# A change to a kernel

A Trainium2 kernel in raw Bass. Each change is traced through the code before it is run; then its result is given, and at the end why.

## The inputs

From the reference program:

~~~python
D_MODEL = 1024
BATCH = 1
SEQ = 256
DEPTH = 2
GRID_W = 64
N_MEM = 256
HEAD_DIM = 64
NORM_EPS = 1e-6
MEM_HEADS = 4
MEM_DIM = MEM_HEADS * HEAD_DIM
MIX_DIM = D_MODEL - MEM_DIM
NA_HEADS = MIX_DIM // HEAD_DIM
NA_WIN_H = 8
NA_WIN_W = 16
NA_QBLK_W = 16
NA_KBLK_W = NA_QBLK_W + NA_WIN_W
NA_IN = 3 * MIX_DIM + MEM_DIM
GLA_HEADS = 4
GLA_DK = MIX_DIM // 2 // GLA_HEADS
GLA_DV = MIX_DIM // GLA_HEADS
GLA_GATE_RANK = 16
GLA_TAU = 16.0
GLA_CHUNK = 64
GLA_IN = 2 * GLA_HEADS * GLA_DK + 2 * MIX_DIM + 2 * GLA_GATE_RANK + MEM_DIM
N_GROUPS = 4
EXPERTS_PER_GROUP = 8
N_EXPERTS = N_GROUPS * EXPERTS_PER_GROUP
TOP_K = 2
EXPERT_FF = 512
MOE_BLOCK = 256
N_NA_LAYERS = (DEPTH + 1) // 2
N_GLA_LAYERS = DEPTH // 2
kernel_name = "hybrid_na_gla_hmoe_encoder"
_drawn_inputs = setup_inputs
def setup_inputs(seed: int = 0) -> dict:
    key = jax.random.key(seed)
    ks = jax.random.split(key, 21)
    nrm = lambda k, shape, s: jax.random.normal(k, shape, jnp.float32) * s
    D = D_MODEL
    return {
        "x": nrm(ks[0], (BATCH, SEQ, D), 1.0),
        "mem": nrm(ks[1], (BATCH, N_MEM, D), 1.0),
        "mem_norm": 1.0 + nrm(ks[2], (D,), 0.02),
        "final_norm": 1.0 + nrm(ks[3], (D,), 0.02),
        "norm_mix": 1.0 + nrm(ks[4], (DEPTH, D), 0.02),
        "norm_ffn": 1.0 + nrm(ks[5], (DEPTH, D), 0.02),
        "w_mem_kv": nrm(ks[6], (DEPTH, D, 2 * MEM_DIM), D ** -0.5),
        "w_out": nrm(ks[7], (DEPTH, D, D), D ** -0.5),
        "na_w_in": nrm(ks[8], (N_NA_LAYERS, D, NA_IN), D ** -0.5),
        "na_rpb": nrm(ks[9], (N_NA_LAYERS, NA_HEADS, 2 * NA_WIN_H - 1, 2 * NA_WIN_W - 1), 0.1),
        "gla_w_in": nrm(ks[10], (N_GLA_LAYERS, D, GLA_IN), D ** -0.5),
        "gla_gate_up": nrm(ks[11], (N_GLA_LAYERS, 2, GLA_GATE_RANK, GLA_HEADS * GLA_DK), GLA_GATE_RANK ** -0.5),
        "gla_gate_bias": nrm(ks[12], (N_GLA_LAYERS, 2, GLA_HEADS * GLA_DK), 0.1),
        "gla_out_norm": 1.0 + nrm(ks[13], (N_GLA_LAYERS, GLA_DV), 0.02),
        "moe_w_group": nrm(ks[14], (DEPTH, D, N_GROUPS), D ** -0.5),
        "moe_b_group": nrm(ks[15], (DEPTH, N_GROUPS), 0.01),
        "moe_w_router": nrm(ks[16], (DEPTH, D, N_EXPERTS), D ** -0.5),
        "moe_b_router": nrm(ks[17], (DEPTH, N_EXPERTS), 0.01),
        "moe_w1": nrm(ks[18], (DEPTH, N_EXPERTS, D, EXPERT_FF), D ** -0.5),
        "moe_w3": nrm(ks[19], (DEPTH, N_EXPERTS, D, EXPERT_FF), D ** -0.5),
        "moe_w2": nrm(ks[20], (DEPTH, N_EXPERTS, EXPERT_FF, D), EXPERT_FF ** -0.5),
    }
def setup_inputs(seed=0):
    import zlib
    import numpy as np
    out = dict(_drawn_inputs(seed))
    spreads = {}
    factors = {'mem_norm': 8.0,
     'final_norm': 27.043,
     'moe_b_group': 29.672,
     'na_rpb': 4.206,
     'gla_gate_up': 4.6,
     'gla_gate_bias': 8.0,
     'gla_out_norm': 31.44,
     'moe_b_router': 8.0,
     'norm_ffn': 2.672}
    for name, (base, spread) in spreads.items():
        noise = np.random.default_rng([zlib.crc32(name.encode()), seed]).standard_normal(out[name].shape)
        drawn = base * np.exp(spread * noise) if base else spread * noise
        out[name] = __import__('jax').numpy.asarray(drawn.astype(out[name].dtype))
    for name, factor in factors.items():
        out[name] = (out[name] * factor).astype(out[name].dtype)
    return out
~~~

## The kernel

This version passes the check below. Parts that the changes do not touch are left out, as marked.

~~~python
from contextlib import ExitStack
import concourse.bass as bass
from concourse import mybir
F32 = mybir.dt.float32
I32 = mybir.dt.int32
ALU = mybir.AluOpType
ACT = mybir.ActivationFunctionType
AX_X = mybir.AxisListType.X
P = 128
D = 1024
T = 256
TT = T // P
KC = D // P
EPS = 1e-6
GRID = 64
DH = 64
MIX = 768
NPAIR = 6
MPAIR = 2
RPB_H, RPB_W = 15, 31
NA_DR = 6
HG, DK, DV, CH = 4, 96, 192, 64
# ... lines 23 to 28 left out
NQ = NE // E4
SELS = 2 * NQ + 2
FILLS = 12
SLOT = 4096
# ... lines 33 to 40 left out
C_ID, C_ONE, C_TRI, C_IOTA, C_IOTAM, C_THR, C_NAM, C_MF, C_MB = 0, 128, 256, 384, 416, 448, 456, 520, 584
# ... lines 42 to 46 left out
N1 = NPAIR + MPAIR
# ... lines 48 to 68 left out
def build(nc, x, mem, mem_norm, final_norm, norm_mix, norm_ffn, w_mem_kv, w_out, na_w_in, na_rpb, gla_w_in,
          gla_gate_up, gla_gate_bias, gla_out_norm, moe_w_group, moe_b_group, moe_w_router, moe_b_router,
          moe_w1, moe_w3, moe_w2, consts, out):
    with ExitStack() as ctx:
        def sb(name, shape, dt=F32):
            return ctx.enter_context(nc.sbuf_tensor(name, shape, dt))
        def sem(name):
            return ctx.enter_context(nc.semaphore(name))
# ... lines 77 to 81 left out
        gbias = sb("gbias", [DK, 2, HG])
        xres = sb("xres", [P, TT, D])
        xs = sb("xs", [P, TT, D])
        st = sb("st", [P, 96])
        scrap = sb("scrap", [P, 2])
        st_dec = sb("st_dec", [DK, 2, HG * NCH])
# ... lines 88 to 90 left out
        work = sb("work", [P, 4096])
        tail = sb("tail", [P, 2048])
        def cut(base, off, *dims, parts=P):
            n = 1
            for v in dims:
                n *= v
            assert off + n <= base.shape[1]
            v = base[0:parts, off:off + n]
            if len(dims) == 1:
                return v
            names = "abcde"[:len(dims)]
            return v.rearrange(f"p ({' '.join(names)}) -> p {' '.join(names)}",
                               **{names[i]: dims[i] for i in range(1, len(dims))})
        ps = ctx.enter_context(nc.psum_tensor("ps", [P, 8, 512], F32))
        ident = cst[:, C_ID:C_ID + P]
# ... lines 106 to 112 left out
        qk = cut(work, 0, 2, 2, T)
        mqT0 = cut(work, 1024, MPAIR, T)
        prob0 = cut(work, 1536, 2, TT, T)
        kTm0 = cut(work, 2560, MPAIR, T)
        vm0 = cut(work, 3072, TT, MPAIR * P)
        rbc0 = cut(work, 3584, T)
        diag0 = cut(work, 3840, TT, P)
        zeros = cut(work, 0, 512)
        pT0 = xs[:, 0, :].rearrange("p (h a k) -> p h a k", h=2, a=TT)
        memT = cut(tail, 0, KC, T)
        hT1, mixT1 = cut(ring, 5 * SLOT, KC, T), cut(ring, 5 * SLOT + 2048, KC, T)
        ki = cut(ring, 7 * SLOT, 2, HG * T, parts=DK)
        qs = cut(ring, 7 * SLOT + 2048, 2, HG * T, parts=DK)
        v1 = cut(ring, 8 * SLOT, TT, MIX)
        g1 = cut(ring, 8 * SLOT + 1536, TT, MIX)
        kT = cut(ring, 8 * SLOT + 3072, HG, T, parts=DK)
        pT1 = cut(ring, 8 * SLOT + 3072, 2, TT, T)
        amask = cut(ring, 8 * SLOT + 3072, 2, HG, TT, CH)
        bcum = cut(work, 0, 2, HG * T, parts=DK)
        qi = cut(work, 2048, 2, HG * T, parts=DK)
        kTm1 = cut(ring, 10 * SLOT, MPAIR, T)
        vm1 = cut(ring, 10 * SLOT + 512, TT, MPAIR * P)
        qT = cut(ring, 10 * SLOT + 1024, HG, T, parts=DK)
        asum = cut(ring, 10 * SLOT + 2048, HG, TT, CH)
        state = [[cut(work, (3 * d + i) * HG * DV, HG, DV, parts=DK) for i in range(3 - d)] for d in range(2)]
        state[1].append(cut(ring, 10 * SLOT + 2560, HG, DV, parts=DK))
        gnorm = cut(ring, 10 * SLOT + 3328, DV)
        gup = cut(ring, 10 * SLOT + 3520, 2 * DK)
        ks = cut(tail, 0, 2, HG * T, parts=DK)
        sig1 = cut(tail, 0, TT, MIX)
        mqT1 = mixT1[:, 6:8, :]
        prob1 = mixT1[:, 0:4, :].rearrange("p (h a) k -> p h a k", h=2)
# ... lines 145 to 152 stand in the diff
        wtok = cut(work, 80, TT, NE + E4)
        sel = cut(work, 160, TT, E4, CAP)
        selw = cut(work, 416, TT, E4, CAP)
        selwT = cut(work, 672, TT, P)
        xsel = cut(work, 928, KC, P)
        sg = cut(work, 1952, FF)
        act = cut(work, 2464, FF)
        actT = cut(work, 2976, FF // P, P)
        yb = cut(work, 928, D)
        xrow = cut(work, 1952, D)
        lg = cut(work, 3488, TT, NG + NE)
        t4a = cut(work, 3576, TT, NG)
        goh = cut(work, 3584, TT, NG)
        gpen = cut(work, 3592, TT, NG)
        me = cut(work, 3600, TT, NE)
        oh1 = cut(work, 3664, TT, NE)
        oh2 = cut(work, 3728, TT, NE)
        t32a = cut(work, 3792, TT, NE)
        t32b = cut(work, 3856, TT, NE)
        msk = cut(work, 3920, TT, NE)
        sc = cut(work, 3984, 16, TT)
        cmp8 = cut(work, 4016, 8)
        ntmp = cut(work, 4024, 2)
        pposx = cut(work, 3576, TT, NE + E4)
        mem_tokens = cut(ring, 9 * SLOT + 2048, TT, D)
        fin = cut(ring, 5 * SLOT, TT, D)
# ... lines 179 to 195 left out
        ring_used = sem("ring_used")
        dchain = sem("dve_chain")
        sp_spare = sem("sp_spare")
        fin_ready, fin_first = sem("final_scale_and_second_half"), sem("final_first_half")
        h_sq = sem("first_half_squares_and_variance")
        next_round = sem("next_round")
        n_sq = sem("squares")
        n_sd = sem("deviation")
        n_xs = sem("scaled")
        n_tr = sem("transposed")
        n_hT = sem("normed")
        kv_mm = sem("memkv_mm")
        kv_cp = sem("memkv_cp")
        v_mm = sem("v_mm")
        v_cp = sem("v_cp")
        mq_cp = sem("mq_cp")
        qk_mm, qk_cp = sem("qk_mm"), sem("qk_cp")
        at_sc = sem("scores")
        at_mx = sem("negmax")
        at_ex = sem("exps")
        at_p = sem("probs")
        at_tr = sem("probsT_mm")
        at_pT = sem("probsT")
        at_o = sem("pv_mm")
        at_oT = sem("mixT")
        s_mask = sem("rpb_masked")
        res = [sem(f"mixed{i}") for i in range(2)]
# ... lines 223 to 230 stand in the diff
        d_b, d_mid, d_last = sem("b_cum"), sem("b_minus_mid"), sem("last_minus_b")
        e_done = sem("decay_exps")
        q_in, k_in, q_st, k_st = sem("q_intra"), sem("k_intra"), sem("q_state"), sem("k_state")
        kst_mm, kst_cp = sem("k_stateT_mm"), sem("k_stateT")
        a_mm, a_cp = sem("a_mm"), sem("a_masked")
        u_mm, u_st = sem("u_mm"), sem("state_ready")
        o_mm, o_sq, o_var, o_sd, o_mix = sem("o_mm"), sem("o_squares"), sem("o_variance"), sem("o_dev"), sem("o_mix")
        m_tr, m_cp = sem("mix_tr"), sem("mix_cp")
        resets = sem("scan_resets")
        pick_half = sem("first_group_first_half_picked")
        wo_half = sem("wout_last_half")
        n_trh = sem("transposed_half")
        n_half = sem("normed_half")
        sel_a0 = sem("first_group_tile0_selected")
        rt_mm = sem("logits")
        rt_d = sem("exp_in")
        rt_e = sem("exp_out")
        rt_m = sem("routed")
        rt_p = sem("positions")
        rt_n = sem("rounds")
        again = [sem(f"positions_kept_and_last_group_selected_again{i}") for i in range(2)]
        half_in = [sem(f"third_slice_half{i % 2}_in{i // 2}") for i in range(4)]
        class Quads:
            def __init__(self, tag):
                self.sel_ready = sem(f"sel_ready_{tag}")
# ... lines 256 to 271 left out
        B1 = PRE0 + NQ * FILLS + 1
        PRE1 = B1 + 10
# ... lines 274 to 294 left out
        rw1 = region(6, 0, 288, KC)
        qkw1 = [[region(3, (3 * t + j) * P * KC, P, KC) if 3 * t + j < 4 else region(9, (3 * t + j - 4) * P * KC, P, KC)
# ... lines 297 to 318 left out
        landed_qk1 = [(ring_in[3], count[3] + 16 * 8), (ring_in[9], count[9] + 16 * 4)]
# ... lines 320 to 326 left out
        free1 = {3: (ring_used, B1 + 3), 9: (ring_used, B1 + 3), 0: (v_mm, 1 + 2 * TT), 1: (ring_used, B1 + 8),
                 2: (ring_used, B1 + 8), 7: (ring_used, B1 + 8), 10: (m_tr, 1), 8: (m_tr, 2), 4: (ring_used, PRE1), 6: (ring_used, PRE1 - 1),
# ... lines 329 to 357 left out
        def small_loads():
            loads = [(gcol[:, 3, :], norm_mix[1].rearrange("(p k) -> p k", k=KC))]
            for l in range(2):
                loads += [(gcol[:, 2 + 2 * l, :], norm_ffn[l].rearrange("(p k) -> p k", k=KC)),
                          (wlog[:, l, :, 0:NG], moe_w_group[l].rearrange("(p k) n -> p k n", k=KC)),
                          (wlog[:, l, :, NG:NG + NE], moe_w_router[l].rearrange("(p k) n -> p k n", k=KC)),
                          (rbias[:, l, 0:NG], moe_b_group[l:l + 1, :].to_broadcast([P, NG])),
                          (rbias[:, l, NG:NG + NE], moe_b_router[l:l + 1, :].to_broadcast([P, NE]))]
            assert SMALL == 16 * (len(loads) + 2)
            return loads
        def gate_loads():
            return [(gnorm, gla_out_norm[0:1, :].to_broadcast([P, DV]))] + [
                (gup[32 * h + 16 * d:32 * h + 16 * d + 16, d * DK:(d + 1) * DK], gla_gate_up[0, d][:, h * DK:(h + 1) * DK])
                for d in range(2) for h in range(HG)]
        block = ctx.enter_context(nc.Block())
        @block.sync
        def _(sp):
# ... lines 375 to 382 left out
            def load(rn, slot, l, g, f, sliced):
# ... lines 384 to 388 left out
                else:
                    dst = slot_view(slot).unsqueeze(1)
# ... lines 391 to 458 left out
            sp.dma_start(rw1, rows(win1, 3 * MIX, 3 * MIX + 288)).then_inc(ring_in[6], 16)
            sp.wait_ge(ring_used, max(last_use(3), last_use(9)))
            for t in range(2):
                for j in range(3):
                    slot = 3 if 3 * t + j < 4 else 9
                    for c0, w0, n in ((0, j * DK, DK), (DK, 3 * DK + 32 * j, 32)):
                        sp.dma_start(qkw1[t][j][:, :, c0:c0 + n],
                                     rows(win1, t * HG * DK + w0, t * HG * DK + w0 + n)).then_inc(ring_in[slot], 16)
# ... lines 467 to 471 left out
            sp.wait_ge(ring_used, B1 + 1)
# ... lines 473 to 479 left out
        def _(pool):
# ... lines 481 to 483 left out
            nc.gpsimd.tensor_tensor(memT, memT, rbc0.unsqueeze(1).to_broadcast([P, KC, T]), ALU.mult).then_inc(s_memT, 1)
            pool.wait_ge(s_rpb, 16 * 2 * NA_DR)
            rows_of = rpbt.rearrange("p h i c -> p (h i) c")
            nc.gpsimd.tensor_tensor(rows_of, rows_of, cst[:, C_NAM:C_NAM + GRID].unsqueeze(1).to_broadcast(
# ... lines 488 to 497 left out
        def _(pe):
            def arrived(a):
                pe.wait_ge(*a)
            def keep_warm(n, bank):
                for _ in range(n):
                    pe.matmul(ps[:, bank, :], ident, cst[:, 0:512], start=True, stop=True)
            def transpose_tile(i, src, a, bank):
                for k in range(KC):
                    t = pe.transpose(ps[:, bank + k // 4, (k % 4) * P:(k % 4) * P + P], src[:, a, k::KC], ident)
# ... lines 507 to 513 left out
            def mem_kv(l):
                w = kvw[l]
                if l == 0:
                    arrived(landed_kv0)
# ... lines 518 to 521 left out
                for m in range(MPAIR):
# ... lines 523 to 551 left out
            def probs_T(n, prob):
                pe.wait_ge(at_p, n + 1)
                for h in range(2):
                    for a in range(TT):
                        for kt in range(TT):
                            t = pe.transpose(ps[:, 4 + h, kt * T + a * P:kt * T + a * P + P],
                                             prob[:, h, a, kt * P:(kt + 1) * P], ident)
# ... lines 559 to 580 left out
            def logits(l, a):
                pe.wait_ge(s_small, SMALL)
                for k in range(KC):
                    if a == 1 and k == 0:
                        pe.wait_ge(n_half, l + 1)
                    elif k == 0 or (a == 1 and k == 4):
                        pe.wait_ge(n_hT, TT * (2 * l + 2) + a + 1)
# ... lines 588 to 621 left out
            def quad(rn, l, c, pick_count, pair, n0, sel_count, sliced=()):
# ... lines 623 to 627 left out
                else:
# ... lines 629 to 634 left out
                    for k in range(KC):
                        t = pe.transpose(ps[:, k // 4, (k % 4) * P:(k % 4) * P + P], xrow[:, k * P:(k + 1) * P], ident)
# ... lines 637 to 641 left out
                def up(m, k, e, w):
                    return pe.matmul(ps[32 * e:32 * e + 32, 4 + m, :], xsel[:, k, 32 * e:32 * e + 32], w,
                                     start=k == 0, stop=k == KC - 1, tile_position=(0, 32 * e))
                def down(j, half, e, w):
                    return pe.matmul(ps[32 * e:32 * e + 32, 6 + half, :], actT[:, j, 32 * e:32 * e + 32], w,
                                     start=j == 0, stop=j == 3, tile_position=(0, 32 * e))
# ... lines 648 to 668 left out
                for a in range(TT):
                    t = pe.transpose(ps[:, 2, a * P:(a + 1) * P], selw[:, a].rearrange("p e s -> p (e s)"), ident)
                t.then_inc(rn.sig.selT_mm, 1)
                pe.wait_ge(rn.sig.act_ready, c + 1)
                for j in range(4):
                    t = pe.transpose(ps[:, 3, j * P:(j + 1) * P], act[:, j::4], ident)
# ... lines 675 to 745 left out
            pe.wait_ge(n_hT, TT)
            mem_kv(0)
            pe.wait_ge(n_hT, TT * 2)
            arrived(landed_v)
            for m in range(MPAIR):
# ... lines 751 to 757 left out
            for m in range(MPAIR):
# ... lines 759 to 768 left out
            for p in range(NPAIR):
                n = MPAIR + p
                if p % 2 == 0:
                    arrived(landed_qk[p // 2])
                if p >= 2:
                    pe.wait_ge(qk_cp, 2 * (p - 1))
                for t_ in range(2):
                    for k in range(KC):
                        t = pe.matmul(ps[:, p % 2, t_ * T:(t_ + 1) * T], qkw[p][t_][:, k, :], hT0[:, k, :],
# ... lines 778 to 785 left out
                scores(0, n, qk[:, p % 2, 0, :], qk[:, p % 2, 1, :])
                if p >= 1:
                    pe.wait_ge(at_oT, n - 1)
                    weighted(n - 1, pT0, v_na(p - 1))
            arrived(landed_wo0[0])
            arrived(landed_wo0[1])
            pe.wait_ge(at_oT, N1 - 2)
            out_proj(0, 0, (6, 7, 0, 1, 2, 3), 5)
            probs_T(N1 - 1, prob0)
            pe.wait_ge(at_oT, N1 - 1)
            out_proj(0, 0, (4,), 5)
            weighted(N1 - 1, pT0, v_na(NPAIR - 1))
            out_proj(0, 1, (0,), 5, 0)
            pe.wait_ge(at_oT, N1)
            out_proj(0, 0, (5,), 5).then_inc(ring_used, 2)
            out_proj(0, 1, (1,), 5, 0)
            pe.wait_ge(res[0], 1)
            transpose_tile(2, xres, 0, NBANK[2][0])
            out_proj(0, 1, (2, 3), 5, 0).then_inc(ring_used, 1)
            logits(0, 0)
            out_proj(0, 1, (6, 7), 5, 0)
            positions0(0)
            out_proj(0, 1, (4,), 5, 0)
            out_last(0)
            route(0)
            experts(0)
# ... lines 812 to 842 stand in the diff
                for h in range(HG):
# ... lines 844 to 854 stand in the diff
            for i in range(2 * TT):
                if i >= 2:
                    pe.wait_ge(v_cp, TT + i - 1)
                token_rows(1, vw1, 0, i // 2, i % 2, i % 2).then_inc(v_mm, 1)
            pe.wait_ge(gq_cp, 4 * 3)
            probs_T(N1, prob1)
            scores(1, N1 + 1, mqT1[:, 1, :], kTm[1][:, 1, :])
            weighted(N1, pT1, v_mem(1, 0))
            pe.wait_ge(k_st, 2)
            pe.wait_ge(v_cp, 3 * TT)
            for d in range(2):
                for a in range(TT):
                    if (d, a) == (1, 1):
                        pe.wait_ge(at_oT, N1 + 1)
                    for h in range(HG):
                        t = pe.transpose(ps[:, KSTB[2 * d + a], h * DK:(h + 1) * DK],
                                         ks[:, d, h * T + a * P:h * T + a * P + P], ident[0:DK, 0:DK])
                    t.then_inc(kst_mm, 1)
            def out_gate(i):
                if i >= 2:
                    pe.wait_ge(g_cp, i - 1)
                t = token_rows(1, gw1, 0, i // 2, i % 2, i % 2)
                t.then_inc(g_mm, 1)
            def update(step):
                if step >= 1:
                    pe.wait_ge(u_st, 2 * step)
                for h in range(HG):
# ... lines 882 to 888 left out
            arrived(landed_gw)
# ... lines 890 to 893 left out
            def within(d):
                for h in range(HG):
# ... lines 896 to 942 left out
            arrived(landed_wo1[0])
            arrived(landed_wo1[1])
            def mix_columns(a):
                pe.wait_ge(o_mix, a + 1)
                for c in range(6):
                    t = pe.transpose(ps[:, (6, 0)[a] + c // 4, (c % 4) * P:(c % 4) * P + P], g1[:, a, c * P:(c + 1) * P],
                                     ident)
# ... lines 950 to 969 left out
        def _(act_e):
# ... lines 971 to 975 left out
            def norm(i):
                src = norm_src(i)
                for a in range(TT):
                    if i in (2, 4):
                        act_e.wait_ge(res[i // 2 - 1], (1, 3)[a])
                    nc.scalar.activation(xs[:, a, :], src[:, a, :], ACT.Square,
                                         accum_out=st[:, 2 * i + a:2 * i + a + 1]).then_inc(n_sq, 1)
                    act_e.wait_ge(n_sq, TT * i + a + 1)
                    nc.scalar.activation(st[:, 24 + 2 * i + a:25 + 2 * i + a], st[:, 2 * i + a:2 * i + a + 1], ACT.Sqrt,
                                         bias=eps[:, 0:1], scale=1.0 / D).then_inc(n_sd, 1)
            def copy_kv(l):
                if l == 0:
                    act_e.wait_ge(s_rbc0, 1)
                    nc.scalar.copy(rbc0, ps[:, 3, 0:T]).then_inc(s_rbc0, 1)
                    act_e.wait_ge(ring_used, 1)
                    for a in range(TT):
                        nc.scalar.mul(vm0[:, a, :], ps[:, KVB[0] + 1, a * 256:a * 256 + 256], st[:, 48 + a:49 + a]).then_inc(kv_cp, 1)
                    return
                act_e.wait_ge(kv_mm, l + 1)
                nc.scalar.copy(kTm[l].rearrange("p m t -> p (m t)"), ps[:, KVB[l], :]).then_inc(kv_cp, 1)
                act_e.wait_ge(ring_used, main[0].used(0, KV_AT * FILLS + 1))
                nc.scalar.copy(vm[l].rearrange("p a n -> p (a n)"), ps[:, KVB[l] + 1, :]).then_inc(kv_cp, 1)
            def exps(l, n, prob, raw):
                act_e.wait_ge(at_mx, n + 1)
                for h in range(2):
                    for a in range(TT):
# ... lines 1002 to 1008 stand in the diff
                nc.scalar.copy(pT.rearrange("p h a k -> p (h a k)"),
                               ps[:, 4:6, :].rearrange("p b n -> p (b n)")).then_inc(at_pT, 1)
            def by_row(t):
                return t.rearrange("p (r c) -> p r c", c=GRID)
            def copy_o(l, n, c):
                act_e.wait_ge(at_o, n + 1)
                if c < NPAIR:
                    nc.scalar.copy(by_row(mixTs[l][:, c, :]), by_row(ps[:, 6, 0:T])[:, :, ::-1]).then_inc(at_oT, 1)
                else:
                    nc.scalar.copy(mixTs[l][:, c, :], ps[:, 6, 0:T]).then_inc(at_oT, 1)
            def route(l):
                act_e.wait_ge(rt_d, 2 * l + 1)
                nc.scalar.activation(t4a, t4a, ACT.Exp).then_inc(rt_e, 1)
                act_e.wait_ge(rt_d, 2 * l + 2)
                nc.scalar.activation(sc[:, 6, :], sc[:, 5, :], ACT.Exp).then_inc(rt_e, 1)
            def first_halves(l):
                i = 3 + 2 * l
                for a in range(TT):
                    act_e.wait_ge(first.added, (l * NQ + NQ - 1) * 4 + 1 + a)
                    nc.scalar.activation(xs[:, a, 0:512], xres[:, a, 0:512], ACT.Square,
                                         accum_out=st[:, 12 + 2 * i + a:13 + 2 * i + a]).then_inc(h_sq, 1)
                for a in range(TT):
                    act_e.wait_ge(h_sq, 4 * l + a + 1)
                    nc.scalar.activation(st[:, 76 + 2 * i + a:77 + 2 * i + a], st[:, 12 + 2 * i + a:13 + 2 * i + a],
                                         ACT.Identity, bias=eps[:, 0:1], scale=1.0 / D).then_inc(h_sq, 1)
# ... lines 1034 to 1070 left out
            def second_halves(l):
                i = 3 + 2 * l
                for a in range(TT):
                    act_e.wait_ge(first.added, (l * NQ + NQ - 1) * 4 + 3 + a)
                    nc.scalar.activation(xs[:, a, 512:D], xres[:, a, 512:D], ACT.Square,
                                         accum_out=st[:, 2 * i + a:2 * i + a + 1]).then_inc(n_sq, 1)
                    act_e.wait_ge(n_sq, TT * i + a + 1)
                    act_e.wait_ge(h_sq, 4 * l + 3 + a)
                    nc.scalar.activation(st[:, 24 + 2 * i + a:25 + 2 * i + a], st[:, 2 * i + a:2 * i + a + 1], ACT.Sqrt,
                                         bias=st[:, 76 + 2 * i + a:77 + 2 * i + a], scale=1.0 / D).then_inc(n_sd, 1)
# ... lines 1081 to 1090 left out
            for m in range(MPAIR):
                exps(0, m, prob0, True)
                if m == 0:
                    act_e.wait_ge(v_mm, 1)
                else:
                    act_e.wait_ge(ring_used, 3)
                nc.scalar.copy(v0[:, m, :].rearrange("p (b n) -> p b n", b=2), ps[:, 0:2, 0:384]).then_inc(v_cp, 1)
                copy_pT(0, m, pT0)
                if m == 0:
                    copy_o(0, 0, 6)
            for p in range(NPAIR):
                n = MPAIR + p
                if p % 2 == 0:
                    act_e.wait_ge(qk_mm, p // 2 + 1)
                else:
                    act_e.wait_ge(ring_used, 3 + (p + 1) // 2)
                nc.scalar.copy(by_row(qk[:, p % 2, 0, :]), by_row(ps[:, p % 2, 0:T])[:, :, ::-1]).then_inc(qk_cp, 1)
                nc.scalar.copy(qk[:, p % 2, 1, :], ps[:, p % 2, T:2 * T]).then_inc(qk_cp, 1)
                if p >= 1:
                    copy_pT(0, n - 1, pT0)
                copy_o(0, n - 1, p - 1 if p >= 1 else 7)
                exps(0, n, prob0, False)
            copy_pT(0, N1 - 1, pT0)
            copy_o(0, N1 - 1, NPAIR - 1)
            table(ACT.Sqrt)
            norm(2)
            route(0)
            experts(0)
# ... lines 1119 to 1132 stand in the diff
            act_e.wait_ge(l_ex, 1)
            nc.scalar.activation(ki, ki, ACT.Ln, bias=1.0).then_inc(l_ln, 1)
            def copy_qk(j):
                if j < 2:
                    act_e.wait_ge(gq_mm, j + 1)
                else:
                    act_e.wait_ge(ring_used, B1 + 3)
                for dst, src in ((slice(0, DK), slice(0, DK)), (slice(32 * j, 32 * j + 32), slice(DK, P))):
                    h = j if dst.start == 0 and dst.stop == DK else HG - 1
                    nc.scalar.mul(qT[dst, h, :], ps[src, 4 + j, 0:T], DK ** -0.5).then_inc(gq_cp, 1)
                    nc.scalar.copy(kT[dst, h, :], ps[src, 4 + j, T:2 * T]).then_inc(gq_cp, 1)
            copy_qk(0)
            copy_qk(1)
            act_e.wait_ge(d_b, 2)
            nc.scalar.activation(qs, bcum, ACT.Exp, scale=1 / 16).then_inc(e_done, 1)
            act_e.wait_ge(d_mid, 2)
            nc.scalar.activation(ki, qi, ACT.Exp, scale=-1 / 16).then_inc(e_done, 1)
            act_e.wait_ge(e_done, 2)
            nc.scalar.activation(qi, qi, ACT.Exp, scale=1 / 16).then_inc(e_done, 1)
            act_e.wait_ge(d_last, 2)
            nc.scalar.activation(ks, ks, ACT.Exp, scale=1 / 16).then_inc(e_done, 1)
            copy_qk(2)
            for i in range(2 * TT):
                act_e.wait_ge(v_mm, i + 2)
                nc.scalar.mul(v1[:, i // 2, (i % 2) * 384:(i % 2) * 384 + 384], ps[:, i % 2, 0:384],
                              tok_v[:, i // 2:i // 2 + 1]).then_inc(v_cp, 1)
# ... lines 1159 to 1162 left out
            for i in range(4):
                act_e.wait_ge(kst_mm, i + 1)
                nc.scalar.copy(ksT[:, i // 2, i % 2].rearrange("p h c -> p (h c)"),
                               ps[:, KSTB[i], 0:HG * DK]).then_inc(kst_cp, 1)
            def copy_gate(i):
                act_e.wait_ge(g_mm, i + 1)
                nc.scalar.mul(g1[:, i // 2, (i % 2) * 384:(i % 2) * 384 + 384], ps[:, i % 2, 0:384],
                              tok_r[:, i // 2:i // 2 + 1]).then_inc(g_cp, 1)
# ... lines 1171 to 1182 left out
            for a in range(TT):
                if a == 0:
                    act_e.wait_ge(o_mm, 1)
                else:
                    act_e.wait_ge(ring_used, B1 + 8)
                for h in range(HG):
                    i = HG * a + h
                    nc.scalar.activation(sqj[:, i * DV:(i + 1) * DV], ps[:, OB[a] + h // 2, (h % 2) * DV:(h % 2 + 1) * DV],
                                         ACT.Square, accum_out=st[:, 64 + i:65 + i]).then_inc(o_sq, 1)
                act_e.wait_ge(o_var, a + 1)
                nc.scalar.activation(st[:, 80 + HG * a:84 + HG * a], st[:, 72 + HG * a:76 + HG * a], ACT.Sqrt).then_inc(o_sd, 1)
# ... lines 1194 to 1200 left out
            act_e.dma_start(fnorm, final_norm.rearrange("(o d) -> o d", o=1).to_broadcast([P, D])).then_inc(s_fn, 16)
            experts(1)
            second_halves(1)
            for a in range(TT):
                act_e.wait_ge(fin_ready, 2 * a + 1)
                nc.scalar.mul(fin[:, a, 0:512], fin[:, a, 0:512], st[:, 58 + a:59 + a]).then_inc(fin_first, 1)
# ... lines 1207 to 1211 left out
        def _(dve):
            V = nc.vector
            cnt = [0]
            def link(ins):
                cnt[0] += 1
                ins.then_inc(dchain, 1)
                dve.wait_ge(dchain, cnt[0])
            def norm_scale(i):
                dve.wait_ge(n_sd, TT * (i + 1))
                link(V.reciprocal(st[:, 48 + 2 * i:50 + 2 * i], st[:, 24 + 2 * i:26 + 2 * i]))
                return st[:, 48 + 2 * i:50 + 2 * i]
            def tile_scale(i, a):
                dve.wait_ge(n_sd, TT * i + a + 1)
                r = st[:, 48 + 2 * i + a:49 + 2 * i + a]
                link(V.reciprocal(r, st[:, 24 + 2 * i + a:25 + 2 * i + a]))
                return r
            def columns(i, a, hdst):
                dve.wait_ge(n_tr, TT * i + a + 1)
                b = NBANK[i][a]
                V.tensor_tensor(hdst[:, :, a * P:(a + 1) * P],
                                ps[:, b:b + 2, :].rearrange("p b (k t) -> p (b k) t", t=P),
                                gcol[:, i, :].unsqueeze(2).to_broadcast([P, KC, P]), ALU.mult).then_inc(n_hT, 1)
            def scale_tokens(i, dst):
                for a in range(TT):
                    V.tensor_scalar(dst[:, a, :], norm_src(i)[:, a, :], tile_scale(i, a), None, ALU.mult).then_inc(n_xs, 1)
            def softmax_max(l, n, prob, raw):
                dve.wait_ge(at_sc, n + 1)
# ... lines 1239 to 1245 stand in the diff
                        bias = rpbt[:, 2 * (n - MPAIR) + h, 2 - 2 * a:6 - 2 * a, :].rearrange("p r c -> p (r c)")
                        link(V.scalar_tensor_tensor(prob[:, h, a, :], ps[:, 2 + h, a * T:(a + 1) * T], DH ** -0.5, bias,
                                                    ALU.mult, ALU.add))
                link(V.tensor_reduce(st[:, 36:40].rearrange("p (h a) -> p h a", h=2), prob, AX_X, ALU.max))
                V.tensor_scalar(st[:, 40:44], st[:, 36:40], -1.0, None, ALU.mult).then_inc(at_mx, 1)
            def softmax_div(l, n, prob):
                dve.wait_ge(at_ex, 4 * (n + 1))
                link(V.reciprocal(st[:, 60:64], st[:, 44:48]))
                V.tensor_tensor(prob.rearrange("p h a k -> p (h a) k"), prob.rearrange("p h a k -> p (h a) k"),
                                st[:, 60:64].unsqueeze(2).to_broadcast([P, 4, T]), ALU.mult).then_inc(at_p, 1)
            def choose(l, a, rms):
                vals, lgg, lge = lg[:, a, :], lg[:, a, 0:NG], lg[:, a, NG:NG + NE]
                top_g, top1, top2, at = (sc[:, j, a:a + 1] for j in (0, 3, 4, 15))
                dve.wait_ge(rt_mm, 2 * l + a + 1)
                link(V.scalar_tensor_tensor(vals, ps[:, LGB[l], a * 64:a * 64 + NG + NE], rms, rbias[:, l, :],
                                            ALU.mult, ALU.add))
                link(V.tensor_reduce(top_g, lgg, AX_X, ALU.max))
                link(V.scalar_tensor_tensor(gpen[:, a, :], lgg, top_g, iotam[:, 0:NG], ALU.is_equal, ALU.mult))
                link(V.tensor_reduce(at, gpen[:, a, :], AX_X, ALU.min))
                link(V.tensor_scalar(gpen[:, a, :], iotam[:, 0:NG], at, -BIG, ALU.not_equal, ALU.mult))
                link(V.tensor_tensor(me[:, a, :].rearrange("p (g e) -> p g e", g=NG), lge.rearrange("p (g e) -> p g e", g=NG),
                                     gpen[:, a, :].unsqueeze(2).to_broadcast([P, NG, EG]), ALU.add))
                link(V.tensor_reduce(top1, me[:, a, :], AX_X, ALU.max))
                link(V.scalar_tensor_tensor(t32a[:, a, :], me[:, a, :], top1, iotam[:, 0:NE], ALU.is_equal, ALU.mult))
                link(V.tensor_reduce(at, t32a[:, a, :], AX_X, ALU.min))
# ... lines 1271 to 1276 left out
            def place(l, a, done):
# ... lines 1278 to 1281 left out
                V.tensor_tensor(sel[:, a], iota.unsqueeze(1).to_broadcast([P, E4, CAP]),
                                ppos[:, a, 0:E4].unsqueeze(2).to_broadcast([P, E4, CAP]), ALU.is_equal).then_inc(done, 1)
# ... lines 1284 to 1287 left out
            def add_and_route(l):
# ... lines 1289 to 1309 left out
                for half in range(2):
# ... lines 1311 to 1314 left out
                    V.tensor_tensor(hTs[l][:, 4 * half:4 * half + 4, P:2 * P],
                                    ps[:, NBANK[i][1] + half, :].rearrange("p (k t) -> p k t", t=P),
                                    gcol[:, i, 4 * half:4 * half + 4].unsqueeze(2).to_broadcast([P, 4, P]),
                                    ALU.mult).then_inc((n_half, n_hT)[half], 1)
# ... lines 1319 to 1322 left out
            def gates(l):
                V.tensor_tensor(t4a, lg[:, :, 0:NG], sc[:, 0, :].unsqueeze(2).to_broadcast([P, TT, NG]),
# ... lines 1325 to 1334 left out
                link(V.tensor_tensor(t32a, oh1, sc[:, 9, :].unsqueeze(2).to_broadcast([P, TT, NE]), ALU.mult))
                link(V.tensor_tensor(t32b, oh2, sc[:, 10, :].unsqueeze(2).to_broadcast([P, TT, NE]), ALU.mult))
                link(V.tensor_tensor(wtok[:, :, 0:NE], t32a, t32b, ALU.add))
            def further_rounds(l):
                link(V.tensor_tensor(cmp8, ntmp[:, 0:1].to_broadcast([P, 8]), cst[:, C_THR:C_THR + 8], ALU.is_gt))
# ... lines 1340 to 1345 left out
            def select(pos, done, g):
                V.tensor_tensor(sel, iota.unsqueeze(1).unsqueeze(1).to_broadcast([P, TT, E4, CAP]),
                                pos[:, :, bass.ds(g * E4, E4)].unsqueeze(3).to_broadcast([P, TT, E4, CAP]),
                                ALU.is_equal).then_inc(done, 1)
            def select_w(done, g, count):
                dve.wait_ge(done, count)
                V.tensor_tensor(selw, sel, wtok[:, :, bass.ds(g * E4, E4)].unsqueeze(3).to_broadcast([P, TT, E4, CAP]),
                                ALU.mult).then_inc(done, 1)
            def quad(rn, l, c, pair, n0, g, sel_count, pos, begin=False, weigh=False):
                for b in range(2):
# ... lines 1356 to 1359 left out
                    V.tensor_tensor(xsel[:, 4 * b:4 * b + 4, :], ps[:, b, :].rearrange("p (k t) -> p k t", t=P),
                                    gcol[:, 2 + 2 * l, 4 * b:4 * b + 4].unsqueeze(2).to_broadcast([P, 4, P]),
# ... lines 1362 to 1412 left out
            V.memset(scrap[:], 1.0).then_inc(s_scrap, 1)
            V.memset(zeros, 0.0).then_inc(s_eps, 1)
            V.memset(eps[:], EPS).then_inc(s_eps, 1)
            dve.wait_ge(s_cst, 16)
            dve.wait_ge(s_gain, 16 * 2)
            for a in range(TT):
                columns(0, a, memT)
            for a in range(TT):
                V.tensor_scalar(diag0[:, a, :], ident, tile_scale(0, a), None, ALU.mult).then_inc(s_diag0, 1)
            dve.wait_ge(s_x, 16)
            scale_tokens(1, xs)
            dve.wait_ge(kv_mm, 1)
            dve.wait_ge(s_rbc0, 2)
            V.tensor_tensor(kTm0, ps[:, KVB[0], :].rearrange("p (m t) -> p m t", m=MPAIR),
                            rbc0.unsqueeze(1).to_broadcast([P, MPAIR, T]), ALU.mult).then_inc(kv_cp, 1)
            for a in range(TT):
                columns(1, a, hT0)
            for n in range(MPAIR):
                softmax_max(0, n, prob0, True)
                softmax_div(0, n, prob0)
            dve.wait_ge(s_mask, 1)
            for n in range(MPAIR, N1):
                softmax_max(0, n, prob0, False)
                softmax_div(0, n, prob0)
            add_and_route(0)
            experts(0)
# ... lines 1439 to 1444 stand in the diff
            for d in range(2):
                V.tensor_tensor(qs[:, d].rearrange("p (h t) -> p h t", t=T),
                                ps[0:DK, 0:HG, d * T:d * T + T],
                                gbias[:, d, :].unsqueeze(2).to_broadcast([DK, HG, T]), ALU.add).then_inc(z_sb, 1)
            dve.wait_ge(z_sb, 2)
            V.scalar_tensor_tensor(ki, qs, -1.0, qs, ALU.mult, ALU.min).then_inc(l_na, 1)
            dve.wait_ge(l_ln, 1)
            link(V.scalar_tensor_tensor(qi, qs, 0.0, ki, ALU.min, ALU.subtract))
            dve.wait_ge(resets, 3)
            V.tensor_tensor_scan(bcum[:, 0], ks[:, 0], qi[:, 0], 0.0, ALU.mult, ALU.add).then_inc(d_b, 1)
            V.tensor_tensor_scan(bcum[:, 1][:, ::-1], ks[:, 1][:, ::-1], qi[:, 1][:, ::-1], 0.0, ALU.mult, ALU.add).then_inc(d_b, 1)
            dve.wait_ge(d_b, 2)
            def chunked(t, d):
                return t[:, d].rearrange("p (n c) -> p n c", c=CH)
            MID, LAST = (CH // 2 - 1, CH // 2), (CH - 1, 0)
            for d in range(2):
                b = chunked(bcum, d)
                V.tensor_tensor(chunked(qi, d), b, b[:, :, MID[d]:MID[d] + 1].to_broadcast([DK, HG * NCH, CH]),
                                ALU.subtract).then_inc(d_mid, 1)
            for d in range(2):
                b = chunked(bcum, d)
                V.tensor_tensor(chunked(ks, d), b[:, :, LAST[d]:LAST[d] + 1].to_broadcast([DK, HG * NCH, CH]), b,
                                ALU.subtract).then_inc(d_last, 1)
            dve.wait_ge(gq_cp, 4 * 3)
            for i, (e, by, s) in enumerate(((qs, qT, None), (ki, kT, k_in), (qi, qT, q_in), (ks, kT, k_st))):
                dve.wait_ge(e_done, i + 1)
                if i == 0:
                    for d in range(2):
                        link(V.tensor_copy(st_dec[:, d, :].unsqueeze(2), chunked(qs, d)[:, :, LAST[d]:LAST[d] + 1]))
# ... lines 1474 to 1476 left out
            for m in range(MPAIR):
# ... lines 1478 to 1480 left out
            for d in range(2):
                dve.wait_ge(a_mm, d + 1)
                link(V.tensor_tensor(amask[:, d].rearrange("p h a c -> p (h a) c"),
                                     ps[:, 2 + d, :].rearrange("p (h c) -> p h c", c=CH),
                                     cst[:, (C_MF, C_MB)[d]:(C_MF, C_MB)[d] + CH].unsqueeze(1).to_broadcast([P, HG * TT, CH]),
                                     ALU.mult))
            V.tensor_tensor(asum, amask[:, 0], amask[:, 1], ALU.add).then_inc(a_cp, 1)
            def new_state(i):
# ... lines 1489 to 1496 left out
                for h in range(HG):
# ... lines 1498 to 1501 left out
            def gate(a):
                dve.wait_ge(g_ex, a + 1)
                dve.wait_ge(s_gate, GATES)
                link(V.scalar_tensor_tensor(g1[:, a, :], g1[:, a, :], tok_r[:, a:a + 1], sig1[:, a, :], ALU.mult, ALU.mult))
                link(V.tensor_tensor(g1[:, a, :].rearrange("p (h v) -> p h v", v=DV),
                                     g1[:, a, :].rearrange("p (h v) -> p h v", v=DV),
                                     gnorm.unsqueeze(1).to_broadcast([P, HG, DV]), ALU.mult))
# ... lines 1509 to 1514 left out
            for a in range(TT):
                dve.wait_ge(o_sq, HG * (a + 1))
                V.tensor_scalar(st[:, 72 + HG * a:76 + HG * a], st[:, 64 + HG * a:68 + HG * a], tok_o[:, a:a + 1], EPS,
                                ALU.mult, ALU.add).then_inc(o_var, 1)
                dve.wait_ge(o_sd, a + 1)
                link(V.reciprocal(st[:, 88 + HG * a:92 + HG * a], st[:, 80 + HG * a:84 + HG * a]))
                o = ps[:, OB[a]:OB[a] + 2, 0:2 * DV].rearrange("p b (h v) -> p b h v", h=2)
                r = st[:, 88 + HG * a:88 + HG * a + HG].rearrange("p (b h) -> p b h", h=2)
                link(V.tensor_tensor(sig1[:, a].rearrange("p (b h v) -> p b h v", b=2, h=2), o,
                                     r.unsqueeze(3).to_broadcast([P, 2, 2, DV]), ALU.mult))
# ... lines 1525 to 1527 left out
            for a in range(TT):
                dve.wait_ge(n_sd, TT * 5 + a + 1)
                r = st[:, 58 + a:59 + a]
                V.reciprocal(r, st[:, 34 + a:35 + a]).then_inc(fin_ready, 1)
# ... lines 1532 to 1553 left out
~~~

## The check

Each version is built for the chip and then run in the instruction-level simulator with its race detector on. The run must end, and the outputs must be finite and agree with the reference within bounds. A version can fail by a data race, a semaphore race, a deadlock, NaN or inf, wrong values, a read of memory that it has not written, or a refusal by the build. The simulator fills memory that was never written with NaN and refuses most reads of bytes that still belong to an earlier tile.

## Change 1, to the kernel above

~~~diff
--- before.py
+++ after.py
@@ -145,8 +145,8 @@
         ksT = xs[:, :, :].rearrange("p a d -> p (a d)")[:, 0:2 * TT * HG * DK].rearrange(
             "p (d a h c) -> p d a h c", d=2, a=TT, h=HG)
         rT = xs[:, :, :].rearrange("p a d -> p (a d)")[:, 1792:2048]
-        rq1 = cut(work, 0, TT, 288)
-        tok_r, tok_v, tok_o = (st[:, i:i + TT] for i in (54, 16, 20))
+        rk1 = cut(work, 0, TT, 32)
+        tok_r, tok_q, tok_max, tok_v, tok_o = (st[:, i:i + TT] for i in (54, 12, 14, 16, 20))
         hTs, mixTs = (hT0, hT1), (mixT0, mixT1)
         kTm, vm = (kTm0, kTm1), (vm0, vm1)
         ppos = cut(work, 0, TT, NE + E4)
@@ -223,8 +223,8 @@
         wo_mm = sem("wout_tile0")
         mq_mm = sem("mq_mm")
         s_tok1 = sem("token_scale")
-        rq_mm, rq_cp, rq_tr = sem("rank_and_mq_rows_mm"), sem("rank_and_mq_rows"), sem("rank_and_mq_tr")
-        r_cp, z_mm, z_sb = sem("rank_cp"), sem("z_mm"), sem("z_biased")
+        rk_cp, rk_tr = sem("rank_rows"), sem("rank_tr")
+        r_mm, r_cp, z_mm, z_sb = sem("rank_mm"), sem("rank_cp"), sem("z_mm"), sem("z_biased")
         gq_mm, gq_cp = sem("gla_qk_mm"), sem("gla_qk_cp")
         g_mm, g_cp, g_ex = sem("g_mm"), sem("g_cp"), sem("g_sigmoid")
         l_na, l_ex, l_ln = sem("neg_abs"), sem("ls_exp"), sem("ls_ln")
@@ -812,31 +812,25 @@
             for a in range(TT):
                 pe.wait_ge(first.added, NQ * 4 - 1 + a)
                 transpose_tile(3, xres, a, NBANK[3][a])
-            pe.wait_ge(n_hT, TT * 4)
             arrived(landed_r)
             for a in range(TT):
+                pe.wait_ge(n_hT, TT * 3 + a + 1)
                 for k in range(KC):
-                    t = pe.matmul(ps[:, 5 + a, 0:288], hT1[:, k, a * P:(a + 1) * P], rw1[:, k, :], start=k == 0, stop=k == KC - 1)
-                t.then_inc((rq_mm, ring_used)[a], 1)
-            arrived(landed_qk1[0])
-            arrived(landed_qk1[1])
-            def qk_rows(j, t_):
+                    t = pe.matmul(ps[:, 4 + 2 * a, 0:32], hT1[:, k, a * P:(a + 1) * P], rw1[:, k, 0:32],
+                                  start=k == 0, stop=k == KC - 1)
+                t.then_inc(r_mm, 1)
+            for m in range(MPAIR):
                 for k in range(KC):
-                    t = pe.matmul(ps[:, 4 + j, t_ * T:(t_ + 1) * T], qkw1[t_][j][:, k, :], hT1[:, k, :],
+                    t = pe.matmul(ps[:, 5, m * T:(m + 1) * T], rw1[:, k, 32 + m * P:32 + (m + 1) * P], hT1[:, k, :],
                                   start=k == 0, stop=k == KC - 1)
-                return t
-            qk_rows(0, 0)
-            for a in range(TT):
-                pe.wait_ge(rq_cp, a + 1)
-                for h in range(HG):
-                    t = pe.matmul(ps[32 * h:32 * h + 32, 7, a * P:(a + 1) * P], rq1[:, a, 0:32], ident,
-                                  start=True, stop=True, tile_position=(0, 32 * h))
-            t.then_inc(rq_tr, 1)
-            for m in range(MPAIR):
-                for a in range(TT):
-                    t = pe.transpose(ps[:, 5, m * T + a * P:m * T + (a + 1) * P], rq1[:, a, 32 + m * P:32 + (m + 1) * P], ident)
-            t.then_inc(rq_tr, 1)
-            qk_rows(0, 1).then_inc(gq_mm, 1)
+                if m == 0:
+                    pe.wait_ge(rk_cp, 2)
+                    for a in range(TT):
+                        for h in range(HG):
+                            t = pe.matmul(ps[32 * h:32 * h + 32, 7, a * P:(a + 1) * P], rk1[:, a, :], ident,
+                                          start=True, stop=True, tile_position=(0, 32 * h))
+                    t.then_inc(rk_tr, 1)
+            t.then_inc(ring_used, 1)
             pe.wait_ge(r_cp, 1)
             pe.wait_ge(s_gate, GATES)
             for d in range(2):
@@ -844,11 +838,17 @@
                     t = pe.matmul(ps[0:DK, h, d * T:d * T + T], gup[32 * h:32 * h + 32, d * DK:(d + 1) * DK],
                                   rT[32 * h:32 * h + 32, :], start=True, stop=True, tile_position=(32 * h, 0))
             t.then_inc(z_mm, 1)
+            arrived(landed_qk1[0])
+            arrived(landed_qk1[1])
             pe.wait_ge(mq_cp, 2)
-            for j in range(1, 3):
-                qk_rows(j, 0)
-                t = qk_rows(j, 1)
-                t.then_inc((gq_mm, ring_used)[j - 1], j)
+            for j in range(3):
+                for t_ in range(2):
+                    for k in range(KC):
+                        t = pe.matmul(ps[:, 4 + j, t_ * T:(t_ + 1) * T], qkw1[t_][j][:, k, :], hT1[:, k, :],
+                                      start=k == 0, stop=k == KC - 1)
+                if j < 2:
+                    t.then_inc(gq_mm, 1)
+            t.then_inc(ring_used, 2)
             pe.wait_ge(z_sb, 2)
             scores(1, N1, mqT1[:, 0, :], kTm[1][:, 0, :])
             arrived(landed_vw)
@@ -1002,7 +1002,7 @@
                         i = 2 * h + a
                         src = ps[:, 2 + h, a * T:(a + 1) * T] if raw else prob[:, h, a, :]
                         nc.scalar.activation(prob[:, h, a, :], src, ACT.Exp, bias=st[:, 40 + i:41 + i],
-                                             scale=DH ** -0.5 if raw else 1.0,
+                                             scale=tok_q[:, a:a + 1] if l else DH ** -0.5 if raw else 1.0,
                                              accum_out=st[:, 44 + i:45 + i]).then_inc(at_ex, 1)
             def copy_pT(l, n, pT):
                 act_e.wait_ge(at_tr, n + 1)
@@ -1119,14 +1119,11 @@
             second_halves(0)
             act_e.wait_ge(s_tok1, 1)
             for a in range(TT):
-                if a == 0:
-                    act_e.wait_ge(rq_mm, 1)
-                else:
-                    act_e.wait_ge(ring_used, B1 + 1)
-                nc.scalar.mul(rq1[:, a, :], ps[:, 5 + a, 0:288], tok_r[:, a:a + 1]).then_inc(rq_cp, 1)
-            act_e.wait_ge(rq_tr, 1)
+                act_e.wait_ge(r_mm, a + 1)
+                nc.scalar.mul(rk1[:, a, :], ps[:, 4 + 2 * a, 0:32], tok_r[:, a:a + 1]).then_inc(rk_cp, 1)
+            act_e.wait_ge(rk_tr, 1)
             nc.scalar.copy(rT, ps[:, 7, 0:T]).then_inc(r_cp, 1)
-            act_e.wait_ge(rq_tr, 2)
+            act_e.wait_ge(ring_used, B1 + 1)
             nc.scalar.copy(mqT1.rearrange("p m t -> p (m t)"), ps[:, 5, :]).then_inc(mq_cp, 1)
             act_e.wait_ge(l_na, 1)
             nc.scalar.activation(ki, ki, ACT.Exp).then_inc(l_ex, 1)
@@ -1239,7 +1236,12 @@
                 if raw:
                     link(V.tensor_reduce(st[:, 36:40].rearrange("p (h a) -> p h a", h=2),
                                          ps[:, 2:4, :].rearrange("p h (a k) -> p h a k", a=TT), AX_X, ALU.max))
-                    V.tensor_scalar(st[:, 40:44], st[:, 36:40], -DH ** -0.5, None, ALU.mult).then_inc(at_mx, 1)
+                    if l == 0:
+                        V.tensor_scalar(st[:, 40:44], st[:, 36:40], -DH ** -0.5, None, ALU.mult).then_inc(at_mx, 1)
+                    else:
+                        V.tensor_tensor(st[:, 40:44].rearrange("p (h a) -> p h a", h=2),
+                                        st[:, 36:40].rearrange("p (h a) -> p h a", h=2),
+                                        tok_max.unsqueeze(1).to_broadcast([P, 2, TT]), ALU.mult).then_inc(at_mx, 1)
                     return
                 for h in range(2):
                     for a in range(TT):
@@ -1439,6 +1441,8 @@
             for a in range(TT):
                 columns(3, a, hT1)
             norm_scale(3)
+            link(V.tensor_scalar(tok_q, tok_r, DH ** -0.5, None, ALU.mult))
+            link(V.tensor_scalar(tok_max, tok_r, -DH ** -0.5, None, ALU.mult))
             link(V.tensor_tensor(tok_v, tok_r, tok_r, ALU.mult))
             V.tensor_scalar(tok_o, tok_v, 1.0 / DV, None, ALU.mult).then_inc(s_tok1, 1)
             dve.wait_ge(z_mm, 1)
~~~

### Trace

1. The hunks, in order.
- Names: `rq1` (`work` 0..575) becomes `rk1` (`work` 0..63). `tok_q` = `st` 12:14 and `tok_max` = `st` 14:16 are new.
- Semaphores: `rq_mm`, `rq_cp`, `rq_tr` go; `rk_cp`, `rk_tr`, `r_mm` come.
- PE: rank rows go to banks 4 and 6 (32 columns). The memory query is computed transposed into bank 5, the rank transposes go to bank 7, and `ring_used` +1 moves to the end of the mq matmuls.
- PE: the gate matmuls (banks 0..3) now precede all q/k projections (banks 4, 5, 6). `landed_qk1` is awaited later.
- ACT `exps`: `scale` is `tok_q` for layer 1.
- ACT: copies of `rk1`, `rT`, `mqT1` under the new waits.
- DVE `softmax_max`: layer 1 multiplies by `tok_max`.
- DVE: two linked ops write `tok_q` and `tok_max`.

2. Do `st` columns 12..15 hold something else? `norm` and `second_halves` write 2i+a, at most 11. `first_halves` writes 12+2i+a with i = 3 or 5, so 18, 19, 22, 23. Deviations take 24..35, softmax 36..47 and 60..63, reciprocals 48..59, the output norm 64..95, and the half variances 82, 83, 86, 87. `tok_v` is 16, 17 and `tok_o` is 20, 21. Among printed lines 12..15 are unused.

3. Are the new scalars written before they are read? DVE runs `norm_scale(3)`, whose reciprocal into `st[:, 54:56]` passes through `link`, which waits on `dchain`. Then `tok_q` and `tok_max` are each linked, `tok_v` is linked, and `tok_o` increments `s_tok1`. ACT executes `act_e.wait_ge(s_tok1, 1)` before any layer 1 `exps`, so `tok_q` is complete by then. DVE reads `tok_max` itself, after the link. The Trainium skill's VectorE page warns that a same-engine read after write needs a semaphore; the link supplies it.

4. Is the arithmetic still the same? Formerly query rows were multiplied by `tok_r`, and the scale was `DH ** -0.5`. Now `mqT1` holds raw columns, and scores at `ps[:, 2 + h, a * T:...]` have query tokens of tile a on partitions. `scale=tok_q[:, a:a + 1]` is r/8 per query, the right axis and tile. The bias is raw max times -r/8. `tok_max.unsqueeze(1).to_broadcast([P, 2, TT])` varies with a and repeats over h, matching `p (h a)`; r is positive, so the maximum stays the maximum. A [P,1] scale beside a [P,1] bias is legal on ScalarE. The layer 1 call of `exps` is in left-out lines; the old all-raw treatment fits it. `tok_q` is chosen on `l`, and layer 1 has only memory pairs.

5. Shapes of the matmuls. `rw1` has 288 columns: 0:32 is rank, 32:160 and 160:288 are the mq pairs. The rank output is [128, 32] and `rk1[:, a, :]` is [128, 32]. With `ident` moving, each head h writes `ps[32h:32h+32, 7, a*P:...]`, with tile position (0, 32h) agreeing with that partition. The mq output for m fills columns m*256..m*256+255 of bank 5, as `mqT1` expects when flattened "p (m t)".

6. Does a `start` destroy a group in progress? In bank 5, m=0 ends with k=7 before m=1 starts. The start clears bits over the bank, not data, so m=0's finished sums stay. The rank transposes between them use bank 7 and are single matmuls. Banks 4 and 6 hold one group each until the q/k projections.

7. Handshake by values. PE: tile 0 waits `n_hT` 7, `r_mm` becomes 1; tile 1 waits 8, `r_mm` becomes 2. `n_hT` reaches 7 only from `columns(3, 0, ...)`, since norms 0 to 2 give six. ACT waits `r_mm` 1 and 2, giving `rk_cp` 1 and 2. PE issues mq m=0, waits `rk_cp` 2, issues eight rank matmuls (`rk_tr` 1), then mq m=1, whose last matmul increments `ring_used`. ACT takes `rk_tr` 1, copies `rT` (`r_cp` 1), waits `ring_used` B1+1, copies mq (`mq_cp` 2). PE waits `r_cp` 1, issues the gates, then waits `mq_cp` 2. No cycle appears.

8. Does `t.then_inc(ring_used, 1)` attach to the right instruction? After the loop `t` is the matmul m=1, k=7. TensorE matmuls complete in program order, so all `rw1` reads are done at B1+1. That is what `sp.wait_ge(ring_used, B1 + 1)` needs. The later `then_inc(ring_used, 2)` gives B1+3 as before, matching `copy_qk(2)` and `free1`. `gq_mm` gets 1 at j=0 and 1 at j=1, matching `j + 1`.

9. PSUM reuse. q/k j=0 overwrites bank 4 and j=2 bank 6, both read by the `rk1` copies; `rk_cp` 2 precedes them. Bank 5 is overwritten by j=1 after `mq_cp` 2. Bank 7 is read by the `rT` copy, before which no later PE write can pass `r_cp` 1. Gates write banks 0..3 after `n_hT` 8, so DVE has read the transposes.

10. The loosened wait: bank 4 is written at `n_hT` 7, while tile 1's transposes may still be unread in `NBANK[3][1]` and the bank after it. Would that include bank 4? `NBANK` is left out, so this stays undecided. Bank 6 is written only after 8, and bank 5 too. No printed line puts the tile 1 pair at 3 or 4, so no failure follows. Earlier expert readers of bank 4 precede: PE waited `first.added` NQ*4, and DVE had gone on to `columns`.

11. Reads of hT1 by tile 0's rank matmuls touch only columns 0:128, written by `columns(3, 0)`; tile 1's write goes to 128:256. The mq matmuls read both, after 8.

12. SBUF reuse. `rk1` lies inside the old `rq1` bytes, and its writer still follows `s_tok1`. `bcum` overwrites `work` 0..: DVE gets there through `z_mm`, which follows `r_cp`, `rk_tr` and the PE reads of `rk1`. `mqT1` is written after B1+1, later than all expert reads in PE order. `rT` is written by ACT after its own `second_halves` writes to `xs`, the same position as before.

13. Moved `arrived(landed_qk1[...])`: SP's q/k loads wait only on `ring_used` of expert uses and precede its wait for B1+1, which PE reaches without them. The gate loads' issuing lines are left out, but nothing printed ties them to `gq_mm`, the one signal that now comes after `s_gate`.

14. Weighing: values, counters and reuse close on printed lines. The riskiest new access is the rank matmul of tile 0 into bank 4 under `pe.wait_ge(n_hT, TT * 3 + a + 1)`. For q/k reuse of that bank it is closed by `pe.wait_ge(rk_cp, 2)`; against tile 1's transposes it depends on the unseen `NBANK`. Should that pair cover bank 4, the failure would be a data race. The forecast is a pass.

Verdict before the run: it passes the check (chance of passing: 83 in 100).

### Result

The version passed the check. It also gave the right result on a Trainium2 chip.

## Why change 1 passed

A near version failed with a data race:

~~~text
PsumBankConflict: PSUM bank conflict (core 0): Activation READ(ps) and the earlier PE WRITE(ps) both use PSUM bank 4, partitions 0-31, and nothing orders them: the earlier instruction is PE instruction #1425 and engine Activation is only synchronized with PE instructions through #1417.
Prior Instruction I-2961 :  PE Matmult out=[dt.float32@ps_set+2112:[[4096, 128], [1, 32]]] in=[dt.float32@ring_set+26592:[[45056, 128], [1, 32]], dt.float32@ring_set+22400:[[45056, 128], [1, 128]]] start_tensor_calc=False stop_tensor_calc=True tile_size=(128, 128) tile_position=(0, 0)  update:S[rank_mm]++1
[cut]
~~~

From that version to this one:

~~~diff
--- before.py
+++ after.py
@@ -817,5 +817,5 @@
                 pe.wait_ge(n_hT, TT * 3 + a + 1)
                 for k in range(KC):
-                    t = pe.matmul(ps[:, 4, a * 64:a * 64 + 32], hT1[:, k, a * P:(a + 1) * P], rw1[:, k, 0:32],
+                    t = pe.matmul(ps[:, 4 + 2 * a, 0:32], hT1[:, k, a * P:(a + 1) * P], rw1[:, k, 0:32],
                                   start=k == 0, stop=k == KC - 1)
                 t.then_inc(r_mm, 1)
@@ -1121,5 +1121,5 @@
             for a in range(TT):
                 act_e.wait_ge(r_mm, a + 1)
-                nc.scalar.mul(rk1[:, a, :], ps[:, 4, a * 64:a * 64 + 32], tok_r[:, a:a + 1]).then_inc(rk_cp, 1)
+                nc.scalar.mul(rk1[:, a, :], ps[:, 4 + 2 * a, 0:32], tok_r[:, a:a + 1]).then_inc(rk_cp, 1)
             act_e.wait_ge(rk_tr, 1)
             nc.scalar.copy(rT, ps[:, 7, 0:T]).then_inc(r_cp, 1)
~~~

The easiest place to break was the pair of rank matmul groups. PE increments `r_mm` after tile 0 and goes on to tile 1 after a wait on `n_hT` alone, which DVE raises, without waiting for ACT, while ACT reads tile 0 after `act_e.wait_ge(r_mm, a + 1)`. That overlap is safe because both sides use `ps[:, 4 + 2 * a, 0:32]`: tile 0 is in bank 4 and tile 1 in bank 6. The later mq matmuls use bank 5. The rank transposes use bank 7, after `pe.wait_ge(rk_cp, 2)`.

The near version used `ps[:, 4, a * 64:a * 64 + 32]`. Its message names a write at `ps_set+2112`, and 2112 = 4·512 + 64, which is tile 1's output in bank 4. The write is PE instruction #1425. ACT is synchronized only through #1417, eight matmuls earlier, so likely the last one of tile 0. The reader is therefore likely the tile 0 `nc.scalar.mul`, though the message prints no id for it.

The rule comes from the message and from the Trainium skill's PSUM page: two engines may not touch one bank and quadrant unordered, even at disjoint columns. The page says the chip raises a collision error. The near version on a chip is not run.

The trace in hindsight. The forecast was right. Steps 7 and 9 carried it, by tracing `r_mm`, `rk_cp` and the reuse of banks 4 to 7. Neither asked whether ACT's read of tile 0 overlaps PE's rank matmuls for tile 1. The bank numbers that answer this stand in steps 1 and 9, but were never set against that overlap. Step 14 named another risk, the tile 1 transposes against bank 4. Step 10 rested on the left-out `NBANK`, and the pass settles that doubt for the simulator. Steps 4 and 13 also leaned on left-out lines, the layer 1 `exps` call and the gate loads. The correct results in the simulator and on the chip bear both out.

To carry over. When a change makes PE produce tiles that ACT drains one by one on per-tile semaphore counts, check that the next tile's matmuls use another PSUM bank or quadrant or wait for the drain; disjoint columns of one bank and quadrant do not separate them.
